# A change to a kernel

A Trainium2 kernel in Tile for eight cores. Each change is traced through the code before it is run; then its result is given, and at the end why.

## The inputs

From the reference program:

~~~python
D_MODEL = 2048
BATCH = 1
SEQ = 256
DEPTH = 1
D_MIX = D_MODEL
D_CONV = D_MIX // 2
CONV_HEADS = 16
D_POOL = D_MIX - D_CONV
POOL_WINDOWS = (2, 4, 8, 16)
N_POOL_GROUPS = len(POOL_WINDOWS)
POOL_GROUP_DIM = D_POOL // N_POOL_GROUPS
CONV_WIDTH = 3
D_IN_PROJ = 3 * D_CONV + D_POOL
D_FF = 4 * D_MODEL
EPS = 1e-6
kernel_name = "hybrid_shortconv_pool_sqrelu_trunk"
_drawn_inputs = setup_float32
def setup_float32(seed: int = 0) -> dict:
    key = jax.random.key(0)
    ks = jax.random.split(key, 12)
    f32 = jnp.float32
    x = jax.random.normal(ks[0], (BATCH, SEQ, D_MODEL), f32)
    w_in = jax.random.normal(ks[1], (DEPTH, D_MODEL, D_IN_PROJ), f32) * D_MODEL ** -0.5
    conv_w = jax.random.normal(ks[2], (DEPTH, CONV_WIDTH, D_CONV), f32) * CONV_WIDTH ** -0.5
    pool_w = jax.random.normal(ks[3], (DEPTH, N_POOL_GROUPS, POOL_GROUP_DIM, POOL_GROUP_DIM), f32) * POOL_GROUP_DIM ** -0.5
    pool_scale = 1.0 + 0.1 * jax.random.normal(ks[4], (DEPTH, D_POOL), f32)
    w_out = jax.random.normal(ks[5], (DEPTH, D_MIX, D_MODEL), f32) * D_MIX ** -0.5
    norm_mix = 1.0 + 0.05 * jax.random.normal(ks[6], (DEPTH, D_MODEL), f32)
    norm_mlp = 1.0 + 0.05 * jax.random.normal(ks[7], (DEPTH, D_MODEL), f32)
    w_up = jax.random.normal(ks[8], (DEPTH, D_MODEL, D_FF), f32) * D_MODEL ** -0.5
    w_down = jax.random.normal(ks[9], (DEPTH, D_FF, D_MODEL), f32) * D_FF ** -0.5
    norm_final = 1.0 + 0.05 * jax.random.normal(ks[10], (D_MODEL,), f32)
    return {"x": x, "w_in": w_in, "conv_w": conv_w, "pool_w": pool_w, "pool_scale": pool_scale,
            "w_out": w_out, "norm_mix": norm_mix, "norm_mlp": norm_mlp, "w_up": w_up,
            "w_down": w_down, "norm_final": norm_final}
def setup_float32(seed=0):
    import zlib
    import numpy as np
    out = dict(_drawn_inputs(seed))
    spreads = {}
    factors = {}
    for name, (base, spread) in spreads.items():
        noise = np.random.default_rng([zlib.crc32(name.encode()), seed]).standard_normal(out[name].shape)
        drawn = base * np.exp(spread * noise) if base else spread * noise
        out[name] = __import__('jax').numpy.asarray(drawn.astype(out[name].dtype))
    for name, factor in factors.items():
        out[name] = (out[name] * factor).astype(out[name].dtype)
    return out
def setup_inputs():
    return {k: jnp.asarray(v).astype(jnp.bfloat16) for k, v in setup_float32(0).items()}
~~~

## The kernel

This version passes the check below.

~~~python
import functools
import ml_dtypes
import numpy as np
from concourse import mybir, bass
from concourse.libnrt import (TRN2_NUM_CORES_PER_NODE, PhysicalAddress, get_dma_mask_from_physical,
                              logical_to_physical_core_id)
F32 = mybir.dt.float32
BF = mybir.dt.bfloat16
ALU = mybir.AluOpType
ACT = mybir.ActivationFunctionType
GROUPS = [list(range(8))]
NODE = TRN2_NUM_CORES_PER_NODE
EPS = 1e-6
D = 2048
T = 256
NW = 2
BW = 144
NF = 8
NR = 6
NA = NF - NR
def input_shard_spec():
    pid_ax = ("core_a", "core_b", "hbm")
    col_ax = ("hbm", "core_a", "core_b")
    return {
        "x": (None, None, "hbm"),
        "w_in": (None, "hbm", None),
        "norm_mix": (None, "hbm"),
        "conv_w": (None, None, pid_ax),
        "pool_w": (None, ("core_a", "core_b"), None, "hbm"),
        "pool_scale": (None, pid_ax),
        "w_out": (None, None, col_ax),
        "norm_mlp": (None, col_ax),
        "w_up": (None, None, pid_ax),
        "norm_final": (col_ax,),
    }
def slot(block):
    return (block % 4) * 2 + block // 4
def core_tables():
    t = np.zeros((8, NW), np.float32)
    for r in range(8):
        t[r, r % 2] = 1.0
    return t
def band_tables():
    b = np.zeros((4, 128, 2, BW), np.float32)
    for g in range(4):
        w = 2 ** (g + 1)
        for t in range(2):
            for o in range(BW):
                tok_o = t * 128 + o
                if tok_o >= T:
                    continue
                for p in range(128):
                    tok = t * 128 + p
                    if tok_o - w < tok <= tok_o:
                        b[g, p, t, o] = 1.0 / min(tok_o + 1, w)
                    if tok == tok_o:
                        b[g, p, t, o] -= 1.0
    return b.astype(ml_dtypes.bfloat16)
@functools.cache
def sibling_plan(node):
    phys_of = [logical_to_physical_core_id(lg, node, trn_type="TRN2") for lg in range(NODE)]
    progs = {}
    for lg, ps in enumerate(phys_of):
        pd = phys_of[lg ^ 1]
        progs[ps] = (lg % 8, pd, get_dma_mask_from_physical(ps, pd))
    return tuple(progs[p] for p in range(NODE))
def kernel(tc, ins, outs):
    nc = tc.nc
    V, S, P, Q, G = nc.vector, nc.scalar, nc.tensor, nc.sync, nc.gpsimd
    out = outs[0]
    win_d = nc.inline_tensor(core_tables(), name="win_c")
    band_d = nc.inline_tensor(band_tables(), name="band_c")
    same_plans = sibling_plan(0) == sibling_plan(1)
    with (
        tc.sbuf_pool(name="sb", bufs=1) as sb,
        tc.psum_pool(name="ps", bufs=7) as ps,
        tc.psum_pool(name="pd", bufs=1) as pdm,
        tc.manual_schedule(),
    ):
        def bank(dt=F32, n=512):
            return ps.tile([128, n], dt, tag="bank", name="bank")
        def gate(load, trig):
            tc.add_manual_dep(load.ins, trig.ins.name,
                              mybir.DependencyInfo(mybir.DependencyClass.Sync, mybir.DependencyReason.DATA))
        warm_sb = sb.tile([128, 512], BF, name="warm_sb")
        warm_ps = pdm.tile([128, 512], F32, name="warm_ps")
        V.memset(warm_sb[:], 0.0)
        def warm(n):
            for _ in range(n):
                P.matmul(warm_ps[:], warm_sb[:, 0:128], warm_sb[:], start=True, stop=True)
        p_pid = P.partition_id()
        own = nc.snap(p_pid % 2 * 128)
        xcol = nc.snap(p_pid // 2 * 256)
        other = nc.snap(128 - own)
        ident = sb.tile([128, 128], BF, name="ident")
        gvec = sb.tile([8, 128], BF, name="gvec")
        x_tok = [sb.tile([128, 1024], BF, name=f"x_tok{t}") for t in range(2)]
        xv = ins["x"][0]
        w_in = {}
        src = ins["w_in"][0].rearrange("(k p) c -> p k c", p=128)
        def load_in(eng, q, si, s, half=(0, 1)):
            if 0 in half:
                w_in[s] = sb.tile([128, 8, 256], BF, name=f"w_in_{s}")
            return [eng.dma_start(out=w_in[s][:, i * 4:(i + 1) * 4, :],
                                  in_=src[:, i * 4:(i + 1) * 4, bass.ds(q * 256 + si * 1024, 256)]) for i in half]
        V.memset(ident[:], 0.0)
        G.affine_select(out=ident[:], in_=ident[:], compare_op=ALU.not_equal, fill=1.0, base=0,
                        pattern=[[-1, 128]], channel_multiplier=1)
        for t in range(2):
            Q.dma_start(out=x_tok[t][:], in_=xv[t * 128:(t + 1) * 128, :])
            if t == 0:
                Q.dma_start(out=gvec[:], in_=ins["norm_mix"][0].rearrange("(a b) -> a b", b=128))
        nc.scalar.preload_act_table_set("sqrt_and_others")
        load_in(S, S.partition_id() // 2, 3, "v")
        pid = Q.partition_id()
        h = pid % 2
        q = pid // 2
        vec = sb.tile([16, 128], BF, name="vec")
        V.memset(vec[:], 0.0)
        win = sb.tile([128, NW], F32, name="win")
        load_in(Q, q, 1, "c")
        Q.dma_start(out=win[:], in_=win_d[bass.ds(pid, 1), :].broadcast_to([128, NW]))
        band = sb.tile([128, 2, BW], BF, name="band")
        Q.dma_start(out=band[:], in_=band_d[bass.ds(q, 1)].rearrange("g p t o -> p (g t) o"))
        load_in(Q, q, 2, "xt", (0,))
        Q.dma_start(out=vec[8:11, :], in_=ins["conv_w"][0])
        Q.dma_start(out=vec[11:12, :], in_=ins["pool_scale"][:, :])
        Q.dma_start(out=vec[12:14, :], in_=ins["norm_mlp"][0].rearrange("(a b) -> a b", b=128))
        pool_w = sb.tile([128, 256], BF, name="pool_w")
        w_out = sb.tile([128, 16, 256], BF, name="w_out")
        w_up = sb.tile([128, 2, 4, 8, 256], BF, name="w_up")
        w_own = sb.tile([128, 1024], BF, name="w_own")
        wu = ins["w_up"][0].rearrange("(h q j p) c -> p j h q c", h=2, q=4, j=2)
        w_dn = sb.tile([128, 4, NR, 512], BF, name="w_dn")
        w_d2 = sb.tile([128, 8, NA, 256], BF, name="w_d2")
        gfin = sb.tile([128, 256], BF, name="gfin")
        def load_up(j, i, par, q0=0, q1=4):
            return Q.dma_start(out=w_up[:, j, i, par + 2 * q0:8:2, :][:, 0:q1 - q0],
                               in_=wu[:, j, par, q0:q1, i * 256:(i + 1) * 256])
        def load_own(c):
            return Q.dma_start(out=w_own[:, c * 512:(c + 1) * 512],
                               in_=ins["w_up"][0, bass.ds(h * 1024 + q * 256, 128), c * 512:(c + 1) * 512])
        def load_out(a, z):
            return Q.dma_start(out=w_out[:, a:z, :],
                               in_=ins["w_out"][0].rearrange("(k p) c -> p k c", p=128)[:, a:z, :])
        onesf = sb.tile([128, 128], F32, name="onesf")
        V.memset(onesf[:], 1.0)
        ones = sb.tile([128, 1], BF, name="ones")
        V.memset(ones[:], 1.0)
        epsb = sb.tile([128, 1], F32, name="epsb")
        V.memset(epsb[:], EPS)
        cx = sb.tile([128, 2 + T], BF, name="cx")
        V.memset(cx[:, 0:2], 0.0)
        yc_all = sb.tile([128, 8, T], BF, name="yc_all")
        yp_all = sb.tile([128, 8, T], BF, name="yp_all")
        xg_all = [sb.tile([128, 8, T], BF, name=f"xg_all{j}") for j in range(2)]
        ss_all = sb.tile([128, 8, 2], F32, name="ss_all")
        u_all = sb.tile([128, 8, NA * T], BF, name="u_all")
        rs_all = [sb.tile([128, 8, 256], BF, name=f"rs_all{t}") for t in range(2)]
        fin_all = [sb.tile([128, 8, 256], BF, name=f"fin_all{t}") for t in range(2)]
        fss_all = [sb.tile([128, 8, 2], F32, name=f"fss_all{t}") for t in range(2)]
        recv = {s: sb.tile([128, T], BF, name=f"recv_{s}") for s in ("c", "xt", "b", "d")}
        ss_recv = sb.tile([128, 2], F32, name="ss_recv")
        recv["v"] = sb.tile([128, 2, 128], BF, name="recv_v")
        shared = [yc_all, yp_all, *xg_all, ss_all, u_all, *rs_all, *fin_all, *fss_all, *recv.values(), ss_recv]
        with tc.collective(replica_groups=GROUPS, shared_outs=[t[:] for t in shared], sems=20) as cc:
            sem = iter(cc.sems)
            sent = next(sem)
            def gather(dst, src, rearr=None, local=False):
                src = src if isinstance(src, bass.AP) else src[:]
                dst = dst if isinstance(dst, bass.AP) else dst[:]
                s = next(sem)
                if rearr is None:
                    inc = cc.remote_dma_broadcast_einops(dst, src, remote_sem=s, repeat="R p f -> S p R f",
                                                          local_sem=sent if local else None)
                    if local:
                        cc.wait_inc(sent, G.remote_dma_broadcast_local_sem_inc, acquire_for_writing=[src])
                else:
                    inc = cc.remote_dma_broadcast_einops(dst, src, remote_sem=s, rearrange=rearr)
                trig = cc.last_trigger
                return (lambda: cc.wait_inc(s, inc, acquire=[dst])), trig
            def swap(dst, src, halves, last=False, local=True):
                s = next(sem)
                for arm in tc.SwitchCoreId([mybir.EngineType.Pool], n=NODE if same_plans else 4 * NODE):
                    rank, pd, mask = sibling_plan(arm.node_id_4 & 1)[arm.pa.phys]
                    assert mask == 0xFFFF
                    pa = PhysicalAddress.from_phys(pd)
                    mine = src[:, 1 - rank % 2, :] if halves else src[:]
                    cc.remote_dma_fused([bass.RemoteDMATransfer(
                        dma_engine_mask=mask, src=mine,
                        dst=bass.Dst(dst[:], rid=pa.rid, pnc=pa.pnc, write_sem=s.sem))],
                        local_sem=sent if local else None)
                    if local:
                        cc.wait_inc(sent, 16, acquire_for_writing=[mine], block_collective=last)
                return lambda: cc.wait_inc(s, 16, acquire=[dst[:]])
            def after(load, inst):
                gate(load, inst)
                return load
            warm(2)
            ss1 = sb.tile([128, 2], F32, name="ss1")
            sq_junk = [sb.tile([128, 1024], BF, name=f"sq_junk{t}") for t in range(2)]
            S.activation(sq_junk[0][:], x_tok[0][:], ACT.Square, accum_out=ss1[:, 0:1])
            xT = sb.tile([128, 8, T], BF, name="xT")
            gT = sb.tile([128, 8], F32, name="gT")
            KV = 5
            gps = bank(BF, 1024)
            P.transpose(gps[:, 0:8], gvec[:], ident[0:8, 0:8])
            V.tensor_copy(gT[:], gps[:, 0:8])
            for t in range(2):
                tps = [bank(BF, 1024), bank(BF, 1024)]
                sl = slice(t * 128, (t + 1) * 128)
                for k in range(8):
                    dst = tps[0][:, k * 128:(k + 1) * 128] if k < KV else tps[1][:, (k - KV) * 128:(k - KV + 1) * 128]
                    P.transpose(dst, x_tok[t][:, k * 128:(k + 1) * 128], ident[:])
                V.tensor_tensor(xT[:, 0:KV, sl], tps[0][:, 0:KV * 128].rearrange("p (k n) -> p k n", k=KV),
                                gT[:, 0:KV].unsqueeze(2).broadcast_to([128, KV, 128]), op=ALU.mult)
                for k in range(KV, 8):
                    S.activation(xT[:, k, sl], tps[1][:, (k - KV) * 128:(k - KV + 1) * 128], ACT.Copy,
                                 scale=gT[:, k:k + 1])
            sq_op = V.scalar_tensor_tensor(sq_junk[1][:], x_tok[1][:], 1.0, x_tok[1][:], op0=ALU.mult, op1=ALU.mult,
                                   accum_out=ss1[:, 1:2])
            ss_wait = swap(ss_recv, ss1, False)
            part, kept, waits = {}, {}, {}
            def proj(s, mids=(), last=False):
                sent_ps, kept[s] = bank(), bank()
                part[s] = sb.tile([128, T], BF, name=f"part_{s}")
                for n in range(16):
                    for at, mid in mids:
                        if n == at:
                            mid()
                    p, off, k = (sent_ps, other, n) if n < 8 else (kept[s], own, n - 8)
                    mm = P.matmul(p[:, 0:T], w_in[s][:, k, bass.ds(off, 128)], xT[:, k, :], start=k == 0, stop=n == 7)
                    if n == 7:
                        op = mm
                        send_op = S.activation(part[s][:], sent_ps[:, 0:T], ACT.Copy)
                        waits[s] = swap(recv[s], part[s], False, last=last)
                return op, send_op
            def total(s):
                waits[s]()
                P.matmul(kept[s][:, 0:T], ident[:], recv[s][:], start=False, stop=True)
                return kept[s]
            vp = [bank(), bank()]
            for t in range(2):
                for k in range(8):
                    v_mm = P.matmul(vp[t][:, 0:256], xT[:, k, t * 128:(t + 1) * 128], w_in["v"][:, k, :],
                                    start=k == 0, stop=k == 7)
                    if t == 1 and k == 1:
                        gate(load_in(Q, q, 2, "xt", (1,))[0], v_mm)
            part_v = sb.tile([128, 2, 2, 128], BF, name="part_v")
            v_op = V.tensor_copy(part_v[:, :, 0, :], vp[0][:, 0:256].rearrange("p (c a) -> p a c", a=2))
            v_evac = S.activation(part_v[:, :, 1, :], vp[1][:, 0:256].rearrange("p (c a) -> p a c", a=2), ACT.Copy)
            part["v"] = part_v[:].rearrange("p a t c -> p a (t c)")
            v_wait = swap(recv["v"], part["v"], True)
            gate(load_in(Q, q, 0, "b")[0], v_op)
            Q.dma_start(out=pool_w[:], in_=ins["pool_w"][0, 0].rearrange("(p a) n -> p (a n)", a=2))
            r1 = sb.tile([128, 2], F32, name="r1")
            r1b = sb.tile([128, T], F32, name="r1b")
            r1sq = sb.tile([128, T], F32, name="r1sq")
            bands = [sb.tile([128, 2, BW], BF, name=f"band{i}") for i in range(3)]
            rl = sb.tile([128, 2, 2, 128], BF, name="rl")
            r1lo = sb.tile([128, 2], F32, name="r1lo")
            ss_wait()
            V.tensor_tensor(r1[:], ss1[:], ss_recv[:], op=ALU.add)
            S.activation(r1[:], r1[:], ACT.Sqrt, bias=epsb[:], scale=1.0 / D)
            V.reciprocal(r1[:], r1[:])
            V.tensor_scalar(bands[2][:, 0, :], band[:, 0, :], r1[:, 0:1], None, op0=ALU.mult)
            S.activation(bands[2][:, 1, :], band[:, 1, :], ACT.Copy, scale=r1[:, 1:2])
            for i in range(2):
                V.tensor_scalar(bands[i][:], bands[2][:], win[:, i:i + 1], None, op0=ALU.mult)
            proj("c")
            load_out(8, 11)
            for t in range(2):
                S.activation(rl[:, 0, t, :], onesf[:], ACT.Copy, scale=r1[:, t:t + 1])
            d_mine = sb.tile([128, T], BF, name="d_mine")
            vecT = sb.tile([128, 16], F32, name="vecT")
            swaps = {}
            def window_mix():
                dp = bank()
                n = 0
                for t in range(2):
                    w = BW if t == 0 else 128
                    for i in range(3):
                        if i == 2 and t == 0:
                            v_wait()
                        lhs = part_v[:, i, t, :] if i < 2 else recv["v"][:, t, :]
                        dp_mm = P.matmul(dp[:, t * 128:t * 128 + w], lhs, bands[i][:, t, 0:w],
                                 start=n == 0, stop=n == 5, skip_group_check=True)
                        n += 1
                V.tensor_copy(d_mine[:], dp[:, 0:T])
                swaps["d"] = swap(recv["d"], d_mine, False)
                gate(load_out(11, 14), dp_mm)
            taps = sb.tile([128, 3, 128], BF, name="taps")
            def rows():
                vps = bank(BF, 1024)
                P.transpose(vps[:, 0:16], vec[:], ident[0:16, 0:16])
                V.tensor_copy(vecT[:], vps[:, 0:16])
                for i in range(3):
                    S.activation(taps[:, i, :], ident[:], ACT.Copy, scale=vecT[:, 8 + i:9 + i])
            def scale_rows():
                V.tensor_scalar(r1lo[:], rl[:, 0, :, 0], -1.0, None, op0=ALU.mult)
                V.tensor_tensor(r1lo[:], r1lo[:], r1[:], op=ALU.add)
                for t in range(2):
                    V.tensor_scalar(rl[:, 1, t, :], onesf[:], r1lo[:, t:t + 1], None, op0=ALU.mult)
                rb_ps = bank()
                for t in range(2):
                    for i in range(2):
                        P.matmul(rb_ps[:, t * 128:(t + 1) * 128], rl[:, i, t, :], ident[:],
                                 start=t == 0 and i == 0, stop=i == 1, skip_group_check=True)
                V.tensor_copy(r1b[:], rb_ps[:, 0:T])
            ct = sb.tile([128, T], F32, name="ct")
            yp = sb.tile([128, T], BF, name="yp")
            br = sb.tile([128, T], F32, name="br")
            def gate_in():
                c_ps = total("c")
                V.tensor_tensor(r1sq[:], r1b[:], r1b[:], op=ALU.mult)
                V.tensor_tensor(ct[:], c_ps[:, 0:T], r1sq[:], op=ALU.mult)
            def pool_mix():
                pp = bank()
                P.matmul(pp[:, 0:T], pool_w[:, bass.ds(own, 128)], d_mine[:], start=True, stop=False)
                swaps["d"]()
                P.matmul(pp[:, 0:T], pool_w[:, bass.ds(other, 128)], recv["d"][:], start=False, stop=True)
                S.activation(yp[:], pp[:, 0:T], ACT.Copy, scale=vecT[:, 11:12])
                swaps["yp"], _ = gather(yp_all, yp, local=True)
            def conv_in():
                V.tensor_tensor(cx[:, 2:], ct[:], total("xt")[:, 0:T], op=ALU.mult)
            def conv():
                cv_ps = bank()
                for i in range(3):
                    P.matmul(cv_ps[:, 0:T], taps[:, i, :], cx[:, i:i + T], start=i == 0, stop=i == 2)
                V.tensor_tensor(br[:], cv_ps[:, 0:T], r1b[:], op=ALU.mult)
            _, xt_send = proj("xt", [(0, rows), (4, window_mix), (13, scale_rows), (15, pool_mix)])
            gate(load_out(14, 16), xt_send)
            load_out(0, 3)
            b_mm, _ = proj("b", [(0, gate_in), (4, conv_in), (12, conv)], last=True)
            yp_wait = swaps["yp"]
            gate(load_out(3, 6), b_mm)
            load_out(6, 8)
            load_own(0)
            o_ps = [bank(), bank()]
            def out_mm(j, k0, y, first, last):
                for k in range(8):
                    P.matmul(o_ps[j][:, 0:T], w_out[:, k0 + k, j * 128:(j + 1) * 128], y[:, k, :],
                             start=first and k == 0, stop=last and k == 7, skip_group_check=True)
            b_ps = total("b")
            y_mine = sb.tile([128, T], BF, name="y_mine")
            y_op = V.tensor_tensor(y_mine[:], b_ps[:, 0:T], br[:], op=ALU.mult)
            yc_wait, _ = gather(yc_all, y_mine)
            gate(load_own(1), y_op)
            load_up(0, 0, 0)
            load_up(0, 0, 1)
            load_up(0, 1, 0, 0, 2)
            yp_wait()
            out_mm(0, 8, yp_all, True, False)
            out_mm(1, 8, yp_all, True, False)
            for j in range(2):
                for t in range(2):
                    P.matmul(o_ps[j][:, t * 128:(t + 1) * 128], x_tok[t][:, j * 128:][:, bass.ds(xcol, 128)], ident[:],
                             start=False, stop=False, skip_group_check=True)
            x2b = sb.tile([128, 2, T], BF, name="x2b")
            x2q = sb.tile([128, 2, T], BF, name="x2q")
            x2g = [sb.tile([128, T], BF, name=f"x2g{j}") for j in range(2)]
            xg_wait = [None, None]
            others = [nc.snap((p_pid + i) % 8 * 256) for i in range(1, 8)]
            yc_wait()
            for j in range(2):
                out_mm(j, 0, yc_all, False, True)
                x2_op = V.tensor_scalar(x2g[j][:], o_ps[j][:, 0:T], vecT[:, 12 + j:13 + j], None, op0=ALU.mult)
                if j == 0:
                    xg_wait[0], _ = gather(xg_all[0], x2g[0])
                    gate(load_up(0, 1, 0, 2, 4), x2_op)
                    load_up(0, 1, 1)
                    for i in (2, 3):
                        load_up(0, i, 0)
                        load_up(0, i, 1)
                S.activation(x2b[:, j, :], o_ps[j][:, 0:T], ACT.Copy)
                S.activation(x2q[:, j, :], o_ps[j][:, 0:T], ACT.Square)
            x2r = sb.tile([128, 2, 256], BF, name="x2r")
            ss_ps = bank()
            res_ps = bank(BF, 1024)
            def turn(j, t):
                P.transpose(res_ps[:, t * 256 + j * 128:t * 256 + (j + 1) * 128], x2b[:, j, t * 128:(t + 1) * 128],
                            ident[:])
            def square(j, t):
                P.matmul(ss_ps[:, t:t + 1], x2q[:, j, t * 128:(t + 1) * 128], ones[:],
                         start=t == 0 and j == 0, stop=j == 1, skip_group_check=True)
            def residual(j, n):
                (turn, square)[n % 2](j, n // 2)
                if n < 3:
                    return
                if j == 1:
                    V.tensor_copy(x2r[:].rearrange("p t c -> p (t c)"), res_ps[:, 0:512])
                    ss_mine = sb.tile([128, 2], F32, name="ss_mine")
                    V.tensor_copy(ss_mine[:], ss_ps[:, 0:2])
                    swaps["ss2"], _ = gather(ss_all, ss_mine)
            u_ps = [bank() for _ in range(4)]
            uT = sb.tile([128, 8, T], BF, name="uT")
            rel = sb.tile([128, 8, T], F32, name="rel")
            r2sq = sb.tile([128, 2], F32, name="r2sq")
            m2 = sb.tile([128, 2], F32, name="m2")
            x2s = sb.tile([128, 2, 256], BF, name="x2s")
            u_wait = None
            for n in range(4):
                residual(0, n)
            for f in range(NF):
                own_mm = P.matmul(u_ps[f // 2][:, (f % 2) * T:(f % 2 + 1) * T], w_own[:, f * 128:(f + 1) * 128], x2g[0][:],
                                  start=f % 2 == 0, stop=False, skip_group_check=True)
            def send_second(mm):
                xg_wait[1], trig = gather(xg_all[1], x2g[1])
                gate(trig, mm)
                gate(load_up(1, 3, 0), mm)
                load_up(1, 3, 1)
                for i in (0, 1, 2):
                    load_up(1, i, 0)
                    load_up(1, i, 1)
                Q.dma_start(out=gfin[:], in_=ins["norm_final"][:].rearrange("(a b) -> a b", a=1).broadcast_to([128, 256]))
                own_rows = ins["w_down"][0, bass.ds(pid * 1024, NR * 128), :].rearrange("(f p) (c n) -> p c f n", p=128, c=4)
                for c in range(4):
                    for i in range(2):
                        fs = slice(i * NR // 2, (i + 1) * NR // 2)
                        Q.dma_start(out=w_dn[:, c, fs, :], in_=own_rows[:, c, fs, :])
                own_cols = ins["w_down"][0, :, bass.ds(h * 1024 + q * 256, 256)].rearrange(
                    "(r f p) c -> p r f c", r=8, f=NF)
                for f in range(NA):
                    Q.dma_start(out=w_d2[:, :, f, :], in_=own_cols[:, :, NR + f, :])
            for j in range(2):
                xg_wait[j]()
                xg = xg_all[j][:].rearrange("p r t -> p (r t)")
                for i in (0, 1, 2, 3) if j == 0 else (3, 0, 1, 2):
                    for half in range(1 if j == 0 else 2):
                        for a in range(2):
                            o = u_ps[i][:, a * T:(a + 1) * T]
                            if j == 0:
                                w = w_up[:, 0, i].rearrange("p r c -> p (r c)")[:, a * 128:]
                                for n, off in enumerate(others):
                                    mm = P.matmul(o, w[:, bass.ds(off, 128)], xg[:, bass.ds(off, T)],
                                             start=False, stop=False, skip_group_check=True)
                                    if i == 0 and a == 0 and 1 < n < 6:
                                        residual(1, n - 2)
                                if i == 0 and a == 0:
                                    send_second(mm)
                            else:
                                for r in range(half, 8, 2):
                                    P.matmul(o, w_up[:, 1, i, r, a * 128:(a + 1) * 128], xg_all[1][:, r, :],
                                             start=False, stop=r == 7, skip_group_check=True)
                    if j == 1:
                        uv = u_ps[i][:].rearrange("p (a b) -> p a b", a=2)
                        for a, z in ((0, T),) if i != 2 else ((0, 128), (128, T)):
                            rl2 = rel[:, 2 * i:2 * i + 2, a:z]
                            S.activation(rl2, uv[:, :, a:z], ACT.Relu)
                            V.tensor_tensor(uT[:, 2 * i:2 * i + 2, a:z], rl2, rl2, op=ALU.mult)
                if j == 0:
                    swaps["ss2"]()
                    V.tensor_reduce(m2[:], ss_all[:].rearrange("p r t -> p t r"), axis=mybir.AxisListType.X, op=ALU.add)
                    V.tensor_scalar(m2[:], m2[:], 1.0 / D, EPS, op0=ALU.mult, op1=ALU.add)
                    V.reciprocal(r2sq[:], m2[:])
                    for t in range(2):
                        V.tensor_scalar(x2s[:, t, :], x2r[:, t, :], m2[:, t:t + 1], None, op0=ALU.mult)
            send = [sb.tile([128, 8, 256], BF, name=f"send{t}") for t in range(2)]
            pay = [sb.tile([128, 256], BF, name=f"pay{t}") for t in range(2)]
            junk = sb.tile([128, 256], F32, name="junk")
            r3 = sb.tile([128, 2], F32, name="r3")
            o_sb = [sb.tile([128, 8, 256], BF, name=f"o_sb{t}") for t in range(2)]
            def down(t, c):
                dps = bank()
                for f in range(NR):
                    P.matmul(dps[:], uT[:, f, t * 128:(t + 1) * 128], w_dn[:, c, f, :], start=f == 0, stop=f == NR - 1)
                V.tensor_copy(send[t][:, slot(2 * c), :], dps[:, 0:256])
                S.activation(send[t][:, slot(2 * c + 1), :], dps[:, 256:512], ACT.Copy)
            rsum = [sb.tile([128, 256], BF, name=f"rsum{t}") for t in range(2)]
            def reduce_part(t, n, c0, c1):
                with nc.allow_low_precision("partials are rounded to bf16 as sent"):
                    V.tensor_reduce(rsum[t][:, c0:c1], rs_all[t][:, 0:n, c0:c1].rearrange("p r c -> p c r"),
                                    axis=mybir.AxisListType.X, op=ALU.add)
            xp = [None, None]
            def add(t, lhsT, rhs, start=False, stop=False, half=(0, 1)):
                if xp[t] is None:
                    xp[t] = [bank(), bank()]
                for i in half:
                    P.matmul(xp[t][i][:, 0:128], lhsT, rhs[:, i * 128:(i + 1) * 128], start=start, stop=stop)
            def gathered(t, r0, r1):
                if r0 == 0:
                    add(t, ident[:], x2s[:, t, :], start=True)
                for r in range(r0, r1):
                    for f in range(NA):
                        c0 = f * T + t * 128
                        add(t, u_all[:, r, c0:c0 + 128], w_d2[:, r, f, :])
            ssq = sb.tile([128, 2, 2], F32, name="ssq")
            def normed(t, rows):
                for i in range(2):
                    S.activation(junk[:, 0:128], xp[t][i][:, 0:128], ACT.Square, scale=r2sq[:, t:t + 1],
                                 accum_out=ssq[:, t, i:i + 1])
                for i in range(2):
                    V.scalar_tensor_tensor(pay[t][:, i * 128:(i + 1) * 128], xp[t][i][:, 0:128], r2sq[:, t:t + 1],
                                           gfin[:, i * 128:(i + 1) * 128], op0=ALU.mult, op1=ALU.mult)
                waits = [gather(fss_all[t], ssq[:, t, :])[0]]
                for a, z in rows:
                    waits.append(gather(fin_all[t][a:z], pay[t][a:z])[0])
                return waits
            def root(t, waits):
                waits[0]()
                V.tensor_reduce(r3[:, t:t + 1], fss_all[t][:], axis=mybir.AxisListType.XY, op=ALU.add)
                S.activation(r3[:, t:t + 1], r3[:, t:t + 1], ACT.Sqrt, bias=epsb[:], scale=1.0 / D)
                V.reciprocal(r3[:, t:t + 1], r3[:, t:t + 1])
            def finish(t, waits, rows, widths, mid=None):
                for n, (a, z) in enumerate(rows):
                    waits[1 + n]()
                    width = widths[n]
                    dst = out[0, t * 128 + a:t * 128 + z, :]
                    r = r3[a:z, t:t + 1]
                    S.activation(o_sb[t][a:z, 6:8, :], fin_all[t][a:z, 5:8:2, :], ACT.Copy, scale=r)
                    for b in (0, 2, 4, 6):
                        if b < 6:
                            if b == 4 and mid:
                                mid()
                            V.tensor_scalar(o_sb[t][a:z, b:b + 2, :], fin_all[t][a:z, slot(b):slot(b) + 3:2, :], r,
                                            None, op0=ALU.mult)
                        if (b + 2) % width == 0:
                            c = b + 2 - width
                            Q.dma_start(out=dst[:, c * 256:(b + 2) * 256],
                                        in_=o_sb[t][a:z, c:b + 2, :].rearrange("p a b -> p (a b)"))
            WHOLE, HALVES = ((0, 128),), ((0, 64), (64, 128))
            for t in (ss_recv, *recv.values(), yp_all, yc_all, xg_all[0], xg_all[1], ss_all):
                ap = t[0:1]
                while len(ap.shape) > 2:
                    ap = ap[:, 0]
                Q.value_load(ap[:, 0:4 // mybir.dt.size(t.dtype)].bitcast(mybir.dt.int32))
            A2A = "R p S f -> S p R f"
            down(0, 0)
            down(1, 0)
            for c in range(1, 4):
                down(0, c)
            rs0, _ = gather(rs_all[0], send[0], A2A)
            u_wait, _ = gather(u_all, uT[:, NR:NF, :].rearrange("p f t -> p (f t)"))
            down(1, 1)
            down(1, 2)
            rs0()
            reduce_part(0, 8, 0, 128)
            down(1, 3)
            rs1, _ = gather(rs_all[1], send[1], A2A)
            reduce_part(0, 8, 128, 256)
            u_wait()
            gathered(0, 0, 8)
            add(0, ident[:], rsum[0][:], stop=True)
            fin0 = normed(0, WHOLE)
            gathered(1, 0, 8)
            rs1()
            reduce_part(1, 4, 0, 256)
            for i in range(2):
                for r in range(4, 8):
                    add(1, ident[:], rs_all[1][:, r, :], half=(i,))
                add(1, ident[:], rsum[1][:], stop=True, half=(i,))
            root(0, fin0)
            fin1 = normed(1, HALVES)
            finish(0, fin0, WHOLE, (2,), lambda: root(1, fin1))
            finish(1, fin1, HALVES, (8, 4))
~~~

## The check

Each version is built for the chip and then run in the instruction-level simulator with its race detector on. The run must end, and the outputs must be finite and agree with the reference within bounds. A version can fail by a data race, a semaphore race, a deadlock, NaN or inf, wrong values, a read of memory that it has not written, or a refusal by the build. The simulator fills memory that was never written with NaN and refuses most reads of bytes that still belong to an earlier tile. Tile gives a tile its slot at its first write; tiles of one tag take their slots in the order in which the code first writes them, while other ready work may be reordered; a deadlock over slots is found when the kernel is built.

## Change 1, to the kernel above

~~~diff
--- before.py
+++ after.py
@@ -155,15 +155,15 @@
         yp_all = sb.tile([128, 8, T], BF, name="yp_all")
         xg_all = [sb.tile([128, 8, T], BF, name=f"xg_all{j}") for j in range(2)]
         ss_all = sb.tile([128, 8, 2], F32, name="ss_all")
-        u_all = sb.tile([128, 8, NA * T], BF, name="u_all")
+        u_all = [sb.tile([128, 8, T], BF, name=f"u_all{f}") for f in range(NA)]
         rs_all = [sb.tile([128, 8, 256], BF, name=f"rs_all{t}") for t in range(2)]
         fin_all = [sb.tile([128, 8, 256], BF, name=f"fin_all{t}") for t in range(2)]
         fss_all = [sb.tile([128, 8, 2], F32, name=f"fss_all{t}") for t in range(2)]
         recv = {s: sb.tile([128, T], BF, name=f"recv_{s}") for s in ("c", "xt", "b", "d")}
         ss_recv = sb.tile([128, 2], F32, name="ss_recv")
         recv["v"] = sb.tile([128, 2, 128], BF, name="recv_v")
-        shared = [yc_all, yp_all, *xg_all, ss_all, u_all, *rs_all, *fin_all, *fss_all, *recv.values(), ss_recv]
-        with tc.collective(replica_groups=GROUPS, shared_outs=[t[:] for t in shared], sems=20) as cc:
+        shared = [yc_all, yp_all, *xg_all, ss_all, *u_all, *rs_all, *fin_all, *fss_all, *recv.values(), ss_recv]
+        with tc.collective(replica_groups=GROUPS, shared_outs=[t[:] for t in shared], sems=21) as cc:
             sem = iter(cc.sems)
             sent = next(sem)
             def gather(dst, src, rearr=None, local=False):
@@ -460,12 +460,17 @@
             junk = sb.tile([128, 256], F32, name="junk")
             r3 = sb.tile([128, 2], F32, name="r3")
             o_sb = [sb.tile([128, 8, 256], BF, name=f"o_sb{t}") for t in range(2)]
+            u_waits = [None] * NA
+            def send_up(f):
+                u_waits[f], trig = gather(u_all[f], uT[:, NR + f, :])
+                return trig
             def down(t, c):
                 dps = bank()
                 for f in range(NR):
-                    P.matmul(dps[:], uT[:, f, t * 128:(t + 1) * 128], w_dn[:, c, f, :], start=f == 0, stop=f == NR - 1)
+                    mm = P.matmul(dps[:], uT[:, f, t * 128:(t + 1) * 128], w_dn[:, c, f, :], start=f == 0, stop=f == NR - 1)
                 V.tensor_copy(send[t][:, slot(2 * c), :], dps[:, 0:256])
                 S.activation(send[t][:, slot(2 * c + 1), :], dps[:, 256:512], ACT.Copy)
+                return mm
             rsum = [sb.tile([128, 256], BF, name=f"rsum{t}") for t in range(2)]
             def reduce_part(t, n, c0, c1):
                 with nc.allow_low_precision("partials are rounded to bf16 as sent"):
@@ -477,13 +482,13 @@
                     xp[t] = [bank(), bank()]
                 for i in half:
                     P.matmul(xp[t][i][:, 0:128], lhsT, rhs[:, i * 128:(i + 1) * 128], start=start, stop=stop)
-            def gathered(t, r0, r1):
-                if r0 == 0:
-                    add(t, ident[:], x2s[:, t, :], start=True)
-                for r in range(r0, r1):
-                    for f in range(NA):
-                        c0 = f * T + t * 128
-                        add(t, u_all[:, r, c0:c0 + 128], w_d2[:, r, f, :])
+            def gathered(t):
+                add(t, ident[:], x2s[:, t, :], start=True)
+                for f in range(NA):
+                    if t == 0:
+                        u_waits[f]()
+                    for r in range(8):
+                        add(t, u_all[f][:, r, t * 128:(t + 1) * 128], w_d2[:, r, f, :])
             ssq = sb.tile([128, 2, 2], F32, name="ssq")
             def normed(t, rows):
                 for i in range(2):
@@ -526,11 +531,12 @@
                 Q.value_load(ap[:, 0:4 // mybir.dt.size(t.dtype)].bitcast(mybir.dt.int32))
             A2A = "R p S f -> S p R f"
             down(0, 0)
-            down(1, 0)
+            mm = down(1, 0)
+            gate(send_up(0), mm)
             for c in range(1, 4):
                 down(0, c)
             rs0, _ = gather(rs_all[0], send[0], A2A)
-            u_wait, _ = gather(u_all, uT[:, NR:NF, :].rearrange("p f t -> p (f t)"))
+            send_up(1)
             down(1, 1)
             down(1, 2)
             rs0()
@@ -538,11 +544,10 @@
             down(1, 3)
             rs1, _ = gather(rs_all[1], send[1], A2A)
             reduce_part(0, 8, 128, 256)
-            u_wait()
-            gathered(0, 0, 8)
+            gathered(0)
             add(0, ident[:], rsum[0][:], stop=True)
             fin0 = normed(0, WHOLE)
-            gathered(1, 0, 8)
+            gathered(1)
             rs1()
             reduce_part(1, 4, 0, 256)
             for i in range(2):
~~~

### Trace

1. The diff, hunk by hunk.
   - `u_all` changes from one tile `[128, 8, 512]` BF to a list of two tiles `[128, 8, 256]` BF.
   - `shared` unpacks `*u_all`, and `sems=20` becomes `sems=21`.
   - `send_up(f)` is new: one gather of `uT[:, NR + f, :]` into `u_all[f]`, keeping its wait in `u_waits[f]` and returning the trigger.
   - `down` names its last matmul `mm` and returns it.
   - `gathered(t)` loses its row range, puts `f` outside `r`, reads `u_all[f]`, and holds the waits when `t == 0`.
   - The tail sends slice 0 after `down(1, 0)`, gated on its matmul. Slice 1 goes where the single send stood, and `u_wait()` is dropped.

2. Space. The old tile held 8 * 512 * 2 = 8192 bytes per partition. The new ones hold 2 * (8 * 256 * 2) = 8192. No other tile is added, so SBUF is unchanged. PSUM still has seven `bank` slots plus `warm_ps`, which is eight banks.

3. Semaphores: is 21 enough, and is it exact? `sent` takes 1. The swaps are ss, v, c, xt, b and d: 6. The gathers before the tail are yp, yc, xg0, xg1 and ss2: 5. The tail has rs0, rs1 and now two for u: 4. `normed(0, WHOLE)` takes one for `fss` and one for `fin`: 2. `normed(1, HALVES)` takes one for `fss` and two for `fin`: 3. The sum is 1 + 6 + 5 + 4 + 2 + 3 = 21. With the single u gather it was 20, which agrees with the old constant. `next(sem)` never runs out, and each u gather has a semaphore of its own, so no increment of one can meet the wait of the other.

4. Shapes of the new gathers. `uT[:, NR + f, :]` with NR = 6 gives `uT[:, 6, :]` and `uT[:, 7, :]`, each `[128, 256]`. The pattern is `"R p f -> S p R f"`, so the destination wants `[128, 8, 256]`, which is what `u_all[f]` is. It is the form `yp` into `yp_all` has: `[128, T]` into `[128, 8, T]`. Both arguments can be `bass.AP` or tile; `src if isinstance(src, bass.AP)` keeps the slice, and `dst[:]` turns the tile into an AP. The partition dimension is dim 0 with 128 rows on both sides.

5. Are the source bytes written before they are sent? In the `j == 1` pass the order is `(3, 0, 1, 2)`. The trip `i = 3` writes `uT[:, 6:8, 0:256]` with `V.tensor_tensor(uT[:, 2 * i:2 * i + 2, a:z], rl2, rl2, ...)`, using the single range `((0, T),)`. That is the first trip, well before `send_up(0)`. Tile tracks the read after the write. Neither send asks for a local semaphore; after the loop `uT` is only read (`down` reads slices 0 to 5). No overwrite exists.

6. Direction of `gate(send_up(0), mm)`. `gate(load, trig)` calls `add_manual_dep(load.ins, trig.ins.name, ...)`. In `gate(load_up(1, 3, 0), mm)` the first argument is the instruction held back and the second the one it follows. Here the Pool trigger follows the last matmul of `down(1, 0)`. Is `cc.last_trigger` the right trigger? `gather` reads it immediately after its own broadcast call, with nothing in between, so it is that broadcast's. `gate(trig, mm)` in `send_second` has the same operand kinds, so the types fit.

7. Could the gate close a cycle? Pool holds at the u0 trigger until the matmul of `down(1, 0)` finishes. That matmul needs `uT` slices 0 to 5, `w_dn[:, 0]` and a bank slot. `uT` comes from ScalarE and VectorE on `u_ps`, whose matmuls need the xg gathers; those were triggered earlier on Pool and their waits precede the tail. `w_dn` is loaded on the sync queue, gated only on the matmul passed to `send_second`. A slot comes free by evacuating `ss_ps`, `res_ps` or a `u_ps` bank, all on VectorE or ScalarE; the `ss2` gather reads `ss_mine` in SBUF, not a bank. None of these needs a Pool instruction placed after the u0 trigger. The rs0, u1 and rs1 gathers stand behind it and are not needed by `down(1, 0)`.

8. Across cores: every core issues u0, rs0, u1, rs1 in that order, and waits on rs0 before rs1 is sent but after u0 and u1 are sent. The u waits stand in `gathered(0)`, after all four sends in the code. If the waits sit on Pool, does one block a send another core needs? The next send is `fss_all[0]` in `normed(0, WHOLE)`, which no u wait depends on. No cross-core cycle forms.

9. Is the destination safe from an early arrival? u0 can now land on a peer before that peer has reached its own tail. `u_all[0]` is its own tile, in a pool with `bufs=1` and a distinct name, and its only compute accesses are the reads in `gathered`. Both tiles are in `shared_outs`, so the collective knows them. An early write meets no earlier reader or writer.

10. Are the reads ordered after the arrivals? In `gathered(0)`, trip f = 0 runs `u_waits[0]()`, which acquires `u_all[0]`, then reads rows 0, 1, ... 7. Trip f = 1 runs `u_waits[1]()`, then reads `u_all[1]`. `u_waits` entries are filled by `send_up(0)` and `send_up(1)` before the call, so neither is `None`. `gathered(1)` waits for nothing, but it comes after `gathered(0)` in the code on the same tiles, already acquired for PE. The matmul of x2s placed ahead of the waits reads `x2s` and `ident`, not u data.

11. Indices and values. The old operand for (r, f, t) was columns `f * 256 + t * 128` to +128 of row r. For r = 3, f = 1, t = 1 that was 384:512. The new one is `u_all[1][:, 3, 128:256]`, which is the same token half of `uT[:, 7, :]`. Its partner `w_d2[:, r, f, :]` is unchanged. All 16 (r, f) pairs occur once for each t, so only the fp32 summation order differs.

12. Accumulation flags. `add(t, ident[:], x2s..., start=True)` still comes first in each of the two banks, and `stop=True` comes last with `rsum`. One group lives in each bank, so by the Trainium skill's PSUM page no other `first_mm` can clear its bits. A pause for `u_waits[1]()` inside the group changes nothing in PSUM. xp banks are still first written in the same order among the `bank` tiles: after `down(1, 3)`, then xp[1].

13. Names. `mm` inside `down` is local and assigned on every trip; NR = 6, so it is defined at the return. The outer `mm = down(1, 0)` replaces a loop variable not used afterwards. The remaining `u_wait = None` is harmless. No three-argument `gathered` call remains.

14. One more broadcast is sent, though the u payload bytes are the same. The Trainium skill warns of descriptor overflow on the Pool queue, but the descriptor count of a remote broadcast does not follow from the printed lines. It remains the residual risk, with no line that makes it fail.

15. Weighing. The riskiest new access is the PE read of `u_all[1]` in the middle of an open accumulation group; `u_waits[f]()` directly ahead of that loop closes it, with its own semaphore. The gated trigger closes no cycle by steps 7 and 8. No fault was found, so the forecast is that the version passes.

Verdict before the run: it passes the check (chance of passing: 90 in 100).

### Result

The version passed the check.

## Why change 1 passed

A near version deadlocked:

~~~text
concourse.bass_interp.DeadlockException: Deadlock detected!
 Core 6 deadlocked waiting for Sem122 (DVE_88), sem=58 is_ge 61 in instruction I-7083
 Core 6 deadlocked waiting for Sem113 (collective_12_88), sem=16 is_ge 32 in instruction I-16151
~~~

From that version to this one:

~~~diff
--- before.py
+++ after.py
@@ -486,5 +486,6 @@
                 add(t, ident[:], x2s[:, t, :], start=True)
                 for f in range(NA):
-                    u_waits[f]()
+                    if t == 0:
+                        u_waits[f]()
                     for r in range(8):
                         add(t, u_all[f][:, r, t * 128:(t + 1) * 128], w_d2[:, r, f, :])
@@ -531,5 +532,6 @@
             A2A = "R p S f -> S p R f"
             down(0, 0)
-            gate(send_up(0), down(1, 0))
+            mm = down(1, 0)
+            gate(send_up(0), mm)
             for c in range(1, 4):
                 down(0, c)
~~~

It holds because each u semaphore is announced once. `gather` returns `lambda: cc.wait_inc(s, inc, acquire=[dst])`, and every call adds its increment to the count that later readers of `dst` wait for. A broadcast of this kind delivers 2 from each of 8 senders, 16 in all, and each `u_all[f]` is sent once. In `gathered`, `if t == 0:` limits the call to the first pass, so matmuls on `u_all[f]` in both passes wait for 16. The second pass needs no call: the acquire covers all later reads of that buffer.

The near version called `u_waits[f]()` in both passes. Readers in `gathered(1)` then needed 32 while 16 could arrive: `Sem113 (collective_12_88), sem=16 is_ge 32`. Counted in code order from `sent` as 0, slot 12 is the first u gather, so the match is likely `u_all[0]`. The DVE line, 58 of 61, is likely work stuck behind it; the message does not name the pair.

The other hunk moves `send_up(0)` after `down(1, 0)`; a count of 16 shows that all the sends on that semaphore landed, so it did not cause this message. The rule is settled tool behaviour, confirmed by the message.

The trace in hindsight. The forecast was right. Step 10 decided it: `gathered(1) waits for nothing` and the tiles are `already acquired`, which is what the guard gives. It did not say that a repeated call would ask for 32 against 16, the danger the guard removes. Step 3's 21 semaphores recount to 21, and step 11's 16 pairs to 8 times 2. Step 8's `If the waits sit on Pool` is a supposition; by default such a wait holds no engine. Step 14 left the remote descriptor count open as not printed: the simulator run raised nothing over it, and no run on a chip is shown.

To carry over. When one gather is split into several and its wait moves into a helper called more than once, count the `cc.wait_inc` calls per semaphore against the broadcasts sent on it, since each call raises the count that later readers need.
